# A change to a kernel

A Trainium2 kernel in raw Bass for eight cores. Each change is traced through the code before it is run; then its result is given, and at the end why.

## The inputs

From the reference program:

~~~python
D_MODEL = 1024
BATCH = 8
SEQ = 2048
DEPTH = 1
DEC_BATCH = 128
DEC_SEQ = 1
PAST_LEN = 16384
PAGE_SIZE = 128
POOL_WINDOWS = (2, 4, 8, 16)
N_POOL_GROUPS = len(POOL_WINDOWS)
POOL_WIDTH = D_MODEL // 2
POOL_GROUP = POOL_WIDTH // N_POOL_GROUPS
POOL_STATE = max(POOL_WINDOWS) - 1
GMLP_WIDTH = D_MODEL // 2
N_GMLP_GROUPS = 4
GMLP_GROUP = GMLP_WIDTH // N_GMLP_GROUPS
CHUNK = 128
D_FF = -(-8 * D_MODEL // (3 * 256)) * 256
IN_WIDTH = POOL_WIDTH + 2 * GMLP_WIDTH + 2 * D_MODEL
EPS = 1e-6
kernel_name = "pool_gmlp_gated_hybrid_step"
def setup_inputs(seed: int = 0) -> dict:
    key = jax.random.key(seed)
    ks = jax.random.split(key, 20)
    f32 = jnp.float32
    def nrm(k, shape, scale):
        return jax.random.normal(k, shape, f32) * scale
    def gain(k, shape):
        return 1.0 + 0.02 * jax.random.normal(k, shape, f32)
    return {
        "x_prompt": nrm(ks[0], (BATCH, SEQ, D_MODEL), 1.0),
        "x_sample": nrm(ks[1], (DEC_BATCH, DEC_SEQ, D_MODEL), 1.0),
        "state_pool": nrm(ks[2], (DEPTH, DEC_BATCH, POOL_STATE, POOL_WIDTH), 1.0),
        "w_in": nrm(ks[3], (DEPTH, D_MODEL, IN_WIDTH), D_MODEL ** -0.5),
        "g_mix": gain(ks[4], (DEPTH, D_MODEL)),
        "w_pool": nrm(ks[5], (DEPTH, N_POOL_GROUPS, POOL_GROUP, POOL_GROUP), POOL_GROUP ** -0.5),
        "s_pool": gain(ks[6], (DEPTH, POOL_WIDTH)),
        "w_s": nrm(ks[7], (DEPTH, N_GMLP_GROUPS, CHUNK, CHUNK), CHUNK ** -0.5),
        "b_s": gain(ks[8], (DEPTH, N_GMLP_GROUPS, CHUNK)),
        "g_v": gain(ks[9], (DEPTH, GMLP_WIDTH)),
        "w_pool_out": nrm(ks[10], (DEPTH, POOL_WIDTH, D_MODEL), POOL_WIDTH ** -0.5),
        "w_gmlp_out": nrm(ks[11], (DEPTH, GMLP_WIDTH, D_MODEL), GMLP_WIDTH ** -0.5),
        "w_out": nrm(ks[12], (DEPTH, D_MODEL, D_MODEL), D_MODEL ** -0.5),
        "g_ffn": gain(ks[13], (DEPTH, D_MODEL)),
        "w_gate": nrm(ks[14], (DEPTH, D_MODEL, D_FF), D_MODEL ** -0.5),
        "w_up": nrm(ks[15], (DEPTH, D_MODEL, D_FF), D_MODEL ** -0.5),
        "w_down": nrm(ks[16], (DEPTH, D_FF, D_MODEL), D_FF ** -0.5),
        "g_final": gain(ks[17], (D_MODEL,)),
    }
~~~

## The kernel

This version passes the check below. Parts that the changes do not touch are left out, as marked.

~~~python
import numpy as np
from contextlib import ExitStack
import concourse.bass as bass
import concourse.mybir as mybir
from concourse.bass_utils import run_bass_kernel_spmd
F32 = mybir.dt.float32
BF16 = mybir.dt.bfloat16
AF = mybir.ActivationFunctionType
ALU = mybir.AluOpType
D = 1024
DFF = 2816
NF = DFF // 128
SEQ = 2048
NSMP = 16
NCORES = 8
TPS = 1024
NSUP = SEQ // TPS
TW = TPS + NSMP
EPS = 1e-6
NSLOT = 4
SLOT_ELEMS = 4096
NBANK = 8
ENGS = ('sp', 'pool', 'act', 'dve', 'pe')
class Prog:
    def __init__(self):
        self.streams = {e: [] for e in ENGS}
        self.seq = {e: 0 for e in ENGS}
        self.waited = {e: {} for e in ENGS}
        self.lw = {}
        self.rd = {}
        self.dcnt = {}
    def _deps(self, eng, reads, writes):
        deps = []
        for r in reads:
            t = self.lw.get(r)
            if t is not None:
                deps.append(t)
        for w in writes:
            t = self.lw.get(w)
            if t is not None:
                deps.append(t)
            deps.extend(self.rd.get(w, ()))
        need = {}
        for (sk, val, peng) in deps:
            if peng == 'pe' and eng == 'pe':
                continue
            if self.waited[eng].get(sk, 0) >= val:
                continue
            if need.get(sk, 0) < val:
                need[sk] = val
        for sk, val in need.items():
            self.waited[eng][sk] = val
        return list(need.items())
    def _commit(self, tok, reads, writes):
        for r in reads:
            self.rd.setdefault(r, []).append(tok)
        for w in writes:
            self.lw[w] = tok
            self.rd[w] = []
    def op(self, eng, fn, reads=(), writes=()):
        waits = self._deps(eng, reads, writes)
        self.seq[eng] += 1
        sk = 'E_' + eng
        tok = (sk, self.seq[eng], eng)
        self._commit(tok, reads, writes)
        self.streams[eng].append((waits, fn, sk, 1))
        return tok
    def dma(self, q, fn, sk, reads=(), writes=()):
        waits = self._deps(q, reads, writes)
        self.dcnt[sk] = self.dcnt.get(sk, 0) + 16
        tok = (sk, self.dcnt[sk], None)
        self._commit(tok, reads, writes)
        self.streams[q].append((waits, fn, sk, 16))
        return tok
    def wait_all(self, eng, sks):
        waits = [(sk, self.dcnt[sk]) for sk in sks if self.dcnt.get(sk, 0) > 0]
        self.streams[eng].append((waits, None, None, 0))
    def sem_keys(self):
        keys = ['E_' + e for e in ('pool', 'act', 'dve', 'pe')]
        keys += sorted(self.dcnt.keys())
        return keys
    def run(self, eng, e, sems):
        for (waits, fn, sk, inc) in self.streams[eng]:
            for (wk, val) in waits:
                e.wait_ge(sems[wk], val)
            if fn is None:
                continue
            ins = fn(e)
            ins.then_inc(sems[sk], inc)
def build_nc():
    nc = bass.Bass("TRN2", target_bir_lowering=False)
    def din(name, shape):
        return nc.dram_tensor(name, list(shape), F32, kind="ExternalInput").ap()
    def dout(name, shape):
        return nc.dram_tensor(name, list(shape), F32, kind="ExternalOutput").ap()
    xp = din("xp", [SEQ, D])
    xs = din("xs", [NSMP, D])
    st = din("st", [NSMP * 15, 512])
    w_in = din("w_in", [D, 3584])
    g_mix = din("g_mix", [1, D])
    w_pool = din("w_pool", [4, 128, 128])
    s_pool = din("s_pool", [1, 512])
    w_s = din("w_s", [4, 128, 128])
    b_s = din("b_s", [1, 512])
    g_v = din("g_v", [1, 512])
    w_po = din("w_po", [512, D])
    w_go = din("w_go", [512, D])
    w_out = din("w_out", [D, D])
    g_ffn = din("g_ffn", [1, D])
    w_gate = din("w_gate", [D, DFF])
    w_up = din("w_up", [D, DFF])
    w_down = din("w_down", [DFF, D])
    g_fin = din("g_fin", [1, D])
    c_ident = din("c_ident", [128, 128])
    c_mask = din("c_mask", [128, 128])
    c_invcnt = din("c_invcnt", [128, 64])
    c_sel = din("c_sel", [120, 128])
    yp = dout("yp", [SEQ, D])
    ys = dout("ys", [NSMP, D])
    npp = dout("npp", [15, 512])
    nps = dout("nps", [NSMP, 15, 512])
    nvs = dout("nvs", [NSMP, 512])
    win_v = w_in.rearrange("(k p) m -> p k m", p=128)
    wpo_v = w_po.rearrange("(k p) m -> p k m", p=128)
    wgo_v = w_go.rearrange("(k p) m -> p k m", p=128)
    wout_v = w_out.rearrange("(k p) m -> p k m", p=128)
    wgate_v = w_gate.rearrange("(k p) m -> p k m", p=128)
    wup_v = w_up.rearrange("(k p) m -> p k m", p=128)
    wdown_v = w_down.rearrange("(f p) m -> p f m", p=128)
    st3 = st.rearrange("(b k) c -> b k c", k=15)
    es = ExitStack()
    with es:
        def sb(name, shape, dt):
            return es.enter_context(nc.sbuf_tensor(name, list(shape), dt))
        def ps(name, shape, dt):
            return es.enter_context(nc.psum_tensor(name, list(shape), dt))
        xbuf = sb("xbuf", [128, 9, D], F32)
        hT = sb("hT", [128, 8, TW], BF16)
        ovl = sb("ovl", [128, 25408], BF16)
        AB = sb("AB", [128, 2, 16 + TPS], F32)
        shr = sb("shr", [128, 2 * (16 + TPS)], F32)
# ... lines 142 to 146 left out
        AB_RES = [('ab', a_, k_) for a_ in range(2) for k_ in ('h', 0, 1, 2)]
        SHR_RES = ['t1', 't2'] + [('gab', a_, b_) for a_ in range(2) for b_ in range(2)]
        xstage_res = [AB_RES, AB_RES, SHR_RES, SHR_RES]
        ring = sb("ring", [128, NSLOT, SLOT_ELEMS], BF16)
        gmix_rep = sb("gmix_rep", [128, D], F32)
        gffn_rep = sb("gffn_rep", [128, D], F32)
        gfin_rep = sb("gfin_rep", [128, D], F32)
        gv_rep = sb("gv_rep", [128, 512], F32)
        ident_f = sb("ident_f", [128, 128], F32)
        ident_b = sb("ident_b", [128, 128], BF16)
        mask_f = sb("mask_f", [128, 128], F32)
        invcnt = sb("invcnt", [128, 4, 16], F32)
        sel = sb("sel", [120, 2, 4, 16], F32)
        stb = sb("stb", [120, 2, 512], F32)
        spT = sb("spT", [128, 4], F32)
        w00rep = sb("w00rep", [128, 4], F32)
        b0rep = sb("b0rep", [128, 4], F32)
        wpool_b = sb("wpool_b", [128, 4, 128], BF16)
        ws_nat = sb("ws_nat", [128, 4, 128], BF16)
        wsT = sb("wsT", [128, 4, 128], BF16)
        bs_rep = sb("bs_rep", [128, 4, 128], BF16)
        mhalf = sb("mhalf", [128, 1], F32)
        NCOL = 96
        ss = sb("ss", [128, NCOL], F32)
        ms = sb("ms", [128, NCOL], F32)
        rs = sb("rs", [128, NCOL], F32)
        halo = sb("halo", [128, 4, 16], F32)
        aTs = sb("aTs", [128, 4, 16], F32)
        stmp = sb("stmp", [128, 16], F32)
        tmp16 = sb("tmp16", [128, 16], F32)
        hb = sb("hb", [128, 2, D], BF16)
        junk = sb("junk", [128, 2, D], BF16)
        ftmp = sb("ftmp", [128, 2, 512], F32)
        gab = shr[:, 0:2048].rearrange("p (a b c) -> p a b c", a=2, b=2)
        vout = sb("vout", [16, 512], F32)
        nppbuf = sb("nppbuf", [16, 512], F32)
        npsbuf = sb("npsbuf", [16, 512], F32)
        o = 0
        pooled = ovl[:, o:o + 4 * TW].rearrange("p (g t) -> p g t", g=4); o += 4 * TW
        paT = ovl[:, o:o + 4 * TW].rearrange("p (g t) -> p g t", g=4); o += 4 * TW
        vtok = ovl[:, o:o + 9 * 512].rearrange("p (n c) -> p n c", n=9); o += 9 * 512
        sgT = ovl[:, o:o + 4 * TW].rearrange("p (g t) -> p g t", g=4); o += 4 * TW
        mergedT = ovl[:, o:o + 8 * TW].rearrange("p (g t) -> p g t", g=8); o += 8 * TW
        assert o <= 25408
        actT = ovl[:, 0:NF * TW].rearrange("p (f t) -> p f t", f=NF)
        PS = [ps("ps%d" % i, [128, 512], F32) for i in range(NBANK)]
        PSB = [p[:, :].bitcast(BF16).rearrange("p (k t) -> p k t", k=8) for p in PS]
        P = Prog()
        state = {'bank': 0, 'col': 0, 'hb': 0, 'ft': 0, 'ga': 0, 'cp': 0, 'jk': 0, 'yb': 0}
        held = set()
        def bank():
            while True:
                b = state['bank']
                state['bank'] = (b + 1) % NBANK
                if b not in held:
                    return b
        def newcol():
            c = state['col']
            state['col'] += 1
            assert c < NCOL
            return c
        def nxt(key, n):
            v = state[key]
            state[key] = (v + 1) % n
            return v
        def slot_view(slot, off, k, m):
            return ring[:, slot, off:off + k * m].rearrange("p (k m) -> p k m", k=k)
        blocks = []
        carry = {}
        for s in range(NSUP):
            for cb in (2, 0, 1):
                blocks.append([(0, 8, 512, win_v[:, :, cb * 512:(cb + 1) * 512])])
            for q in range(4):
                blocks.append([(0, 8, 256, win_v[:, :, 1536 + q * 256:1536 + (q + 1) * 256]),
                               (2048, 8, 256, win_v[:, :, 2560 + q * 256:2560 + (q + 1) * 256])])
                blocks.append([(0, 4, 256, wpo_v[:, :, q * 256:(q + 1) * 256]),
                               (1024, 4, 256, wgo_v[:, :, q * 256:(q + 1) * 256])])
            for half in range(2):
                blocks.append([(0, 8, 512, wout_v[:, :, half * 512:(half + 1) * 512])])
            for j in range(NF // 2):
                blocks.append([(0, 8, 256, wgate_v[:, :, j * 256:(j + 1) * 256]),
                               (2048, 8, 256, wup_v[:, :, j * 256:(j + 1) * 256])])
            for (f0, nf) in ((0, 6), (6, 8), (14, 8)):
                for half in range(2):
                    blocks.append([(0, nf, 512, wdown_v[:, f0:f0 + nf, half * 512:(half + 1) * 512])])
        rstate = {'issued': 0, 'next': 0}
        def ring_issue(j):
            slot = j % NSLOT
            for pi, (off, k, m, src) in enumerate(blocks[j]):
                dst = slot_view(slot, off, k, m)
                P.dma('pool',
                      (lambda e, dst=dst, src=src: e.dma_start(out=dst, in_=src)),
                      'w%d' % slot, reads=(), writes=[('ring', slot, pi)])
            fin = ('w%d' % slot, P.dcnt['w%d' % slot], None)
            for pi in range(len(blocks[j])):
                P.lw[('ring', slot, pi)] = fin
            rstate['issued'] = j + 1
        def ring_next():
            j = rstate['next']
            rstate['next'] += 1
            assert j < rstate['issued']
            slot = j % NSLOT
            return j, slot, [('ring', slot, 0), ('ring', slot, 1)]
        def ring_release(j):
            if j + NSLOT < len(blocks):
                assert rstate['issued'] == j + NSLOT
                ring_issue(j + NSLOT)
        cres = []
        def cdma(q, dst, src, res, noncontig=False, own=None):
            def fn(e, dst=dst, src=src):
                if noncontig:
                    with nc.allow_non_contiguous_dma(reason="tiny constant"):
                        return e.dma_start(out=dst, in_=src)
                return e.dma_start(out=dst, in_=src)
            if own is not None:
                P.dma(q, fn, own, reads=(), writes=[res])
                return
            sk = {'sp': 'cst', 'act': 'csta', 'pool': 'cstp'}[q]
            P.dma(q, fn, sk, reads=(), writes=[res])
            cres.append((sk, res))
        def xload(sidx, slot):
            R = 128 if slot < 8 else NSMP
            src = xp[sidx * TPS + slot * 128:sidx * TPS + (slot + 1) * 128, :] if slot < 8 else xs[:, :]
            P.dma('sp', (lambda e: e.dma_start(out=xbuf[:R, slot, :], in_=src)),
                  'x%d' % slot, reads=(), writes=[('x', slot, 0), ('x', slot, 1)])
        cdma('act', gmix_rep[:, :], g_mix[0:1, :].partition_broadcast(128), 'gmix', own='c_gmix')
        for slot in range(4):
            xload(0, slot)
        cdma('pool', ident_b[:, :], c_ident[:, :], 'ident_b', own='c_idb')
        for slot in range(4, 9):
            xload(0, slot)
        cdma('act', ident_f[:, :], c_ident[:, :], 'ident_f')
        cdma('act', mask_f[:, :], c_mask[:, :], 'mask_f')
        cdma('act', invcnt[:, :, :], c_invcnt.rearrange("p (g t) -> p g t", g=4), 'invcnt')
        cdma('act', sel[:, :, :, :], c_sel.rearrange("p (h g t) -> p h g t", h=2, g=4), 'sel')
        cdma('act', stb[:, 0, :], st[0:120, :], 'stb')
        cdma('act', stb[:, 1, :], st[120:240, :], 'stb1')
        cdma('sp', spT[:, :], s_pool.rearrange("o (g p) -> p (o g)", p=128), 'spT', True)
        cdma('sp', gv_rep[:, :], g_v[0:1, :].partition_broadcast(128), 'gv')
        cdma('sp', w00rep[:, :], w_s[:, 0, 0:1].rearrange("g o -> o g").partition_broadcast(128), 'w00', True)
        cdma('sp', b0rep[:, :], b_s.rearrange("o (g i) -> o g i", g=4)[:, :, 0].partition_broadcast(128), 'b0', True)
        def late_pool_consts():
            cdma('pool', wpool_b[:, :, :], w_pool.rearrange("g c d -> c g d"), 'wpool', own='c_wpool')
            cdma('pool', ws_nat[:, :, :], w_s.rearrange("g i j -> i g j"), 'ws_nat', own='c_wsnat')
            cdma('pool', bs_rep[:, :, :].rearrange("p g i -> p (g i)"), b_s[0:1, :].partition_broadcast(128),
                 'bs_rep', own='c_bsrep')
            for j in range(1, NSLOT):
                ring_issue(j)
        cdma('sp', gffn_rep[:, :], g_ffn[0:1, :].partition_broadcast(128), 'gffn')
        cdma('sp', gfin_rep[:, :], g_fin[0:1, :].partition_broadcast(128), 'gfin')
        for (sk, res) in cres:
            P.lw[res] = (sk, P.dcnt[sk], None)
        ring_issue(0)
        P.dma('sp', lambda e: e.dma_start(out=nps[:, 0:14, :], in_=st3[:, 1:15, :]), 'omisc')
        P.op('dve', lambda e: e.memset(ss[:, :], 0.0), writes=[('ss', c) for c in range(NCOL)])
        P.op('dve', lambda e: e.memset(mhalf[:, :], -0.5), writes=['mhalf'])
        def mm_group(out, lhs_fn, rhs_fn, n):
            def fn(e):
                ins = None
                for i in range(n):
                    ins = e.matmul(out=out, lhsT=lhs_fn(i), rhs=rhs_fn(i), start=(i == 0), stop=(i == n - 1))
                return ins
            return fn
        def rstd_stages(src_ap, R, width, src_res):
            k = newcol()
            def st_sq():
                ji = nxt('jk', 2)
                P.op('act', lambda e: e.activation(out=junk[:R, ji, 0:width], in_=src_ap, func=AF.Square,
                                                   accum_out=ss[:R, k:k + 1]),
                     reads=list(src_res), writes=[('ss', k), ('junk', ji)])
            def st_rs():
                P.op('dve', lambda e: e.tensor_scalar(out=ms[:R, k:k + 1], in0=ss[:R, k:k + 1],
                                                      scalar1=1.0 / width, scalar2=EPS,
                                                      op0=ALU.mult, op1=ALU.add),
                     reads=[('ss', k)], writes=[('ms', k)])
                P.op('pool', lambda e: e.tensor_tensor(out=rs[:R, k:k + 1], in0=ms[:R, k:k + 1],
                                                       in1=mhalf[:R, 0:1], op=ALU.pow),
                     reads=[('ms', k), 'mhalf'], writes=[('rs', k)])
            return k, st_sq, st_rs
        def rstd_chain(src_ap, R, width, src_res):
            k, a, b = rstd_stages(src_ap, R, width, src_res)
            a()
            b()
            return k
        def norm_stages(slot, R, col0, grep, gres, copy_eng=None, src=None, src_res=None):
            xres = [('x', slot, 0), ('x', slot, 1)] if src_res is None else list(src_res)
            xsrc = xbuf[:R, slot, :] if src is None else src
            k, st_sq, st_rs = rstd_stages(xsrc, R, D, xres)
            box = {}
            def st_h():
                hi = nxt('hb', 2)
                box['hi'] = hi
                P.op('dve', lambda e: e.scalar_tensor_tensor(out=hb[:R, hi, :], in0=xsrc,
                                                             scalar=rs[:R, k:k + 1], in1=grep[:R, :],
                                                             op0=ALU.mult, op1=ALU.mult),
                     reads=xres + [('rs', k), gres], writes=[('hb', hi)])
            def st_tr():
                hi = box['hi']
                b = bank()
                def trf(e):
                    ins = None
                    for kc in range(8):
                        ins = e.transpose(out=PSB[b][:, kc, :R], in_=hb[:R, hi, kc * 128:(kc + 1) * 128],
                                          identity=ident_b[:R, :R])
                    return ins
                P.op('pe', trf, reads=[('hb', hi), 'ident_b'], writes=[('ps', b)])
                src = PSB[b][:, :, :R]
                dst = hT[:, :, col0:col0 + R]
                ce = copy_eng if copy_eng is not None else 'act'
                if ce == 'act':
                    P.op('act', lambda e: e.activation(out=dst, in_=src, func=AF.Copy),
                         writes=[('hT', slot, 0), ('hT', slot, 1), ('ps', b)])
                else:
                    P.op('dve', lambda e: e.tensor_copy(out=dst, in_=src),
                         writes=[('hT', slot, 0), ('hT', slot, 1), ('ps', b)])
            return [st_sq, st_rs, st_h, st_tr]
        def pipeline(steps, lags):
            n = len(steps)
            for i in range(n + max(lags)):
                for si in range(len(lags)):
                    t = i - lags[si]
                    if 0 <= t < n:
                        steps[t][si]()
        def hT_res(tl):
            r = []
            for t in tl:
                r += [('hT', t, 0), ('hT', t, 1)]
            return r
        def ws_prep():
            wb_ = bank()
            def ws_tr(e):
                ins = None
                for g in range(4):
                    ins = e.transpose(out=PSB[wb_][:, g, :], in_=ws_nat[:, g, :], identity=ident_b[:, :])
                return ins
            P.op('pe', ws_tr, reads=['ws_nat', 'ident_b'], writes=[('ps', wb_)])
            for g in range(4):
                P.op('dve', lambda e, g=g: e.tensor_tensor(out=wsT[:, g, :], in0=PSB[wb_][:, g, :], in1=mask_f[:, :],
                                                           op=ALU.mult),
                     reads=['mask_f'], writes=[('wsT', g), ('ps', wb_)])
        for s in range(NSUP):
# ... lines 388 to 396 left out
            wv = slot_view(cslot, 0, 8, 512)
            def c_tile(slot, R, col0, wv=wv, cres_=cres_):
                b = bank()
                P.op('pe', mm_group(PS[b][:R, :],
                                    lambda i, col0=col0, R=R: hT[:, i, col0:col0 + R],
                                    lambda i, wv=wv: wv[:, i, :], 8),
                     reads=cres_ + hT_res([slot]), writes=[('ps', b)])
                fi = nxt('ft', 2)
                P.op('act', lambda e, b=b, fi=fi, R=R: e.activation(out=ftmp[:R, fi, :], in_=PS[b][:R, :],
                                                                   func=AF.Gelu_apprx_tanh),
                     reads=[], writes=[('ftmp', fi), ('ps', b)])
                k = rstd_chain(ftmp[:R, fi, :], R, 512, [('ftmp', fi)])
                if slot < 8:
                    P.op('dve', lambda e, fi=fi, R=R, k=k, slot=slot: e.scalar_tensor_tensor(
                        out=vtok[:R, slot, :], in0=ftmp[:R, fi, :], scalar=rs[:R, k:k + 1], in1=gv_rep[:R, :],
                        op0=ALU.mult, op1=ALU.mult),
                         reads=[('ftmp', fi), ('rs', k), 'gv'], writes=[('vtok', slot)])
                else:
                    P.op('dve', lambda e, fi=fi, R=R, k=k: e.scalar_tensor_tensor(
                        out=vout[:R, :], in0=ftmp[:R, fi, :], scalar=rs[:R, k:k + 1], in1=gv_rep[:R, :],
                        op0=ALU.mult, op1=ALU.mult),
                         reads=[('ftmp', fi), ('rs', k), 'gv'], writes=['vout'])
                    P.op('dve', lambda e, R=R, slot=slot: e.tensor_copy(out=vtok[:R, slot, :], in_=vout[:R, :]),
                         reads=['vout'], writes=[('vtok', slot)])
                    P.dma('sp', lambda e: e.dma_start(out=nvs[:, :], in_=vout[:NSMP, :]), 'omisc', reads=['vout'])
            if s == 0:
                pipeline([norm_stages(slot, R, col0, gmix_rep, 'gmix') for (slot, R, col0) in tts],
                         [0, 1, 2, 3])
                late_pool_consts()
            if s == 0:
                for (slot, R, col0) in tts:
                    c_tile(slot, R, col0)
                ws_prep()
            else:
                nsd = carry['nsd45']
                for c_ in (0, 1):
                    c_tile(*tts[c_])
                for t_ in (6, 7):
                    nsd[t_][3]()
                for (slot, R, col0) in tts[2:]:
                    c_tile(slot, R, col0)
            ring_release(cj)
            bj, bslot, bres = ring_next()
            wv = slot_view(bslot, 0, 8, 512)
            b4_list = []
            deferred_ops = []
            npp_pending = []
            for g in range(4):
# ... lines 445 to 449 left out
                else:
                    P.op('dve', lambda e, ai=ai, g=g: e.tensor_copy(out=AB[:, ai, 0:16], in_=halo[:, g, :]),
                         reads=[('halo', g)], writes=[('ab', ai, 'h')])
                for ci, (c0, W, tl) in enumerate(nts):
                    b = bank()
                    P.op('pe', mm_group(PS[b][:, :W],
                                        lambda i, g=g, wv=wv: wv[:, i, g * 128:(g + 1) * 128],
                                        lambda i, c0=c0, W=W: hT[:, i, c0:c0 + W], 8),
                         reads=bres + hT_res(tl), writes=[('ps', b)])
                    Wp = min(W, TPS - c0)
                    P.op('act', lambda e, b=b, ai=ai, c0=c0, W=Wp: e.activation(
                        out=AB[:, ai, 16 + c0:16 + c0 + W], in_=PS[b][:, :W], func=AF.Copy),
                         reads=[], writes=[('ab', ai, ci), ('ps', b)])
                    if Wp < W:
                        P.op('act', lambda e, b=b, g=g, Wp=Wp, W=W: e.activation(
                            out=aTs[:, g, :], in_=PS[b][:, Wp:W], func=AF.Copy),
                             reads=[], writes=[('aTs', g), ('ps', b)])
                while npp_pending:
                    npp_pending.pop(0)()
                def pool_chain(g=g, w=w, ai=ai, abres=abres, defer=False):
                    def OP(*a_, **k_):
                        if defer:
                            deferred_ops.append(lambda: P.op(*a_, **k_))
                        else:
                            P.op(*a_, **k_)
                    L = TPS
                    A = AB[:, ai, :]
                    OP('dve', lambda e, A=A: e.tensor_tensor(out=t1[:, 1:16 + L], in0=A[:, 1:16 + L],
                                                               in1=A[:, 0:15 + L], op=ALU.add),
                         reads=abres, writes=['t1'])
                    if g >= 1:
                        OP('dve', lambda e: e.tensor_tensor(out=t2[:, 3:16 + L], in0=t1[:, 3:16 + L],
                                                              in1=t1[:, 1:14 + L], op=ALU.add),
                             reads=['t1'], writes=['t2'])
                    if g >= 2:
# ... lines 485 to 508 left out
                        def npp_ops(A=A, g=g, abres=abres):
                            b = bank()
                            P.op('pe', lambda e: e.transpose(out=PS[b][:15, 0:128], in_=A[:, L + 1:L + 16],
                                                             identity=ident_f[:, :]),
                                 reads=abres + ['ident_f'], writes=[('ps', b)])
                            P.op('act', lambda e: e.activation(out=nppbuf[:15, g * 128:(g + 1) * 128],
                                                               in_=PS[b][:15, 0:128], func=AF.Copy),
                                 reads=[], writes=[('nppbuf', g), ('ps', b)])
# ... lines 517 to 553 left out
                def atr(e, b=b):
                    ins = None
                    for g in range(4):
                        ins = e.transpose(out=PS[b][:NSMP, g * 128:(g + 1) * 128], in_=aTs[:, g, :],
                                          identity=ident_f[:, :])
                    return ins
# ... lines 560 to 581 left out
                    def spat(e, bS=bS, g=g, ptl=ptl):
                        ins = None
                        for j, tslot in enumerate(ptl):
                            ins = e.matmul(out=PS[bS][:, j * 128:(j + 1) * 128],
                                           lhsT=vtok[:, tslot, g * 128:(g + 1) * 128], rhs=wsT[:, g, :],
                                           start=True, stop=True)
                        return ins
# ... lines 589 to 622 left out
            for q in range(4):
# ... lines 624 to 629 left out
                for dl in range(2):
                    d = 2 * q + dl
                    for (c0, W, tl) in nts:
# ... lines 633 to 648 left out
                        P.op('pe', mm_group(PS[bP][:, :W],
                                            lambda i, dl=dl, pow_=pow_: pow_[:, i, dl * 128:(dl + 1) * 128],
                                            lambda i, c0=c0, W=W: paT[:, i, c0:c0 + W], 4),
                             reads=fres + [('paT', gg, c0) for gg in range(4)], writes=[('ps', bP)])
                        P.op('dve', lambda e, bP=bP, gi=gi, W=W: e.tensor_tensor(
                            out=gab[:, gi, 0, :W], in0=gab[:, gi, 0, :W], in1=PS[bP][:, :W], op=ALU.mult),
                             reads=[('gab', gi, 0)], writes=[('gab', gi, 0), ('ps', bP)])
                        P.op('pe', mm_group(PS[bQ][:, :W],
                                            lambda i, dl=dl, gow=gow: gow[:, i, dl * 128:(dl + 1) * 128],
                                            lambda i, c0=c0, W=W: sgT[:, i, c0:c0 + W], 4),
                             reads=fres + [('sgT', gg, c0) for gg in range(4)], writes=[('ps', bQ)])
                        P.op('dve', lambda e, bQ=bQ, gi=gi, W=W: e.tensor_tensor(
                            out=gab[:, gi, 1, :W], in0=gab[:, gi, 1, :W], in1=PS[bQ][:, :W], op=ALU.mult),
                             reads=[('gab', gi, 1)], writes=[('gab', gi, 1), ('ps', bQ)])
                        P.op('dve', lambda e, gi=gi, d=d, c0=c0, W=W: e.tensor_tensor(
                            out=mergedT[:, d, c0:c0 + W], in0=gab[:, gi, 0, :W], in1=gab[:, gi, 1, :W], op=ALU.add),
                             reads=[('gab', gi, 0), ('gab', gi, 1)], writes=[('mergedT', d, c0)])
                ring_release(ej)
                ring_release(fj)
            def h_mm(gw, uw, hres, fl, c0, W, tl):
                bG = bank(); bU = bank()
                P.op('pe', mm_group(PS[bG][:, :W],
                                    lambda i: gw[:, i, fl * 128:(fl + 1) * 128],
                                    lambda i: hT[:, i, c0:c0 + W], 8),
                     reads=hres + hT_res(tl), writes=[('ps', bG)])
                P.op('pe', mm_group(PS[bU][:, :W],
                                    lambda i: uw[:, i, fl * 128:(fl + 1) * 128],
                                    lambda i: hT[:, i, c0:c0 + W], 8),
                     reads=hres + hT_res(tl), writes=[('ps', bU)])
                return bG, bU
            def h_evac(f, c0, W, bG, bU):
                fi = nxt('ft', 2)
                P.op('act', lambda e: e.activation(out=ftmp[:, fi, :W], in_=PS[bG][:, :W], func=AF.Silu),
                     reads=[], writes=[('ftmp', fi), ('ps', bG)])
                P.op('dve', lambda e: e.tensor_tensor(
                    out=actT[:, f, c0:c0 + W], in0=ftmp[:, fi, :W], in1=PS[bU][:, :W], op=ALU.mult),
                     reads=[('ftmp', fi)], writes=[('actT', f, c0), ('ps', bU)])
# ... lines 686 to 694 left out
            for (slot, R, col0) in tts:
                def st_mm(slot=slot, R=R, col0=col0):
                    c0n = chunk_of[slot]
                    for half in range(2):
# ... lines 699 to 707 left out
                ns = norm_stages(slot, R, col0, gffn_rep, 'gffn', copy_eng='act')
                def st0(st_mm=st_mm, sq=ns[0]):
                    st_mm()
                    sq()
# ... lines 712 to 744 left out
            for bk, (f0, nf) in enumerate(fgroups[:2]):
                for half in range(2):
# ... lines 747 to 755 left out
                    for (slot, R, col0) in tts:
                        def st_mm(slot=slot, R=R, col0=col0, wv=wv, ires=ires, half=half, f0=f0, nf=nf):
                            c0n = chunk_of[slot]
                            b = bank()
# ... lines 760 to 788 left out
            for (slot, R, col0) in (tts[4:] + tts[:4]):
                def st_mm(slot=slot, R=R, col0=col0, f0=f0, nf=nf, wvs_=wvs_, iress=iress):
                    c0n = chunk_of[slot]
                    for half in range(2):
# ... lines 793 to 804 left out
                def st0(st_mm=st_mm, st_sq=st_sq):
                    st_mm()
                    st_sq()
# ... lines 808 to 845 left out
            ring_release(ij1)
        P.wait_all('sp', ['o0', 'o1', 'o2', 'o3', 'o4', 'omisc'])
        sems = {}
        for key in P.sem_keys():
            sems[key] = es.enter_context(nc.semaphore(key))
        with nc.Block() as block:
            @block.sync
            def _(e):
                P.run('sp', e, sems)
            @block.gpsimd
            def _(e):
                P.run('pool', e, sems)
            @block.scalar
            def _(e):
                P.run('act', e, sems)
            @block.vector
            def _(e):
                P.run('dve', e, sems)
            @block.tensor
            def _(e):
                P.run('pe', e, sems)
    return nc
def _consts():
    ident = np.eye(128, dtype=np.float32)
    mask = np.triu(np.ones((128, 128), dtype=np.float32))
    invcnt = np.zeros((128, 4, 16), dtype=np.float32)
    sel = np.zeros((120, 2, 4, 16), dtype=np.float32)
    for g in range(4):
        w = 2 ** (g + 1)
        for t in range(16):
            invcnt[:, g, t] = 1.0 / min(w, t + 1)
        for bl in range(8):
            for k in range(15):
                if k >= 16 - w:
                    for h in range(2):
                        sel[bl * 15 + k, h, g, 8 * h + bl] = 1.0 / w
    return ident, mask, invcnt.reshape(128, 64), sel.reshape(120, 128)
_NC_CACHE = {}
def kernel(x_prompt, x_sample, state_pool, w_in, g_mix, w_pool, s_pool, w_s, b_s, g_v,
           w_pool_out, w_gmlp_out, w_out, g_ffn, w_gate, w_up, w_down, g_final):
    f = lambda a: np.ascontiguousarray(np.asarray(a, dtype=np.float32))
    if 'nc' not in _NC_CACHE:
        _NC_CACHE['nc'] = build_nc()
    nc = _NC_CACHE['nc']
    ident, mask, invcnt, sel = _consts()
    x_prompt = f(x_prompt); x_sample = f(x_sample); state_pool = f(state_pool)
    shared = {
        "w_in": f(w_in)[0], "g_mix": f(g_mix).reshape(1, D), "w_pool": f(w_pool)[0],
        "s_pool": f(s_pool).reshape(1, 512), "w_s": f(w_s)[0], "b_s": f(b_s).reshape(1, 512),
        "g_v": f(g_v).reshape(1, 512), "w_po": f(w_pool_out)[0], "w_go": f(w_gmlp_out)[0],
        "w_out": f(w_out)[0], "g_ffn": f(g_ffn).reshape(1, D), "w_gate": f(w_gate)[0],
        "w_up": f(w_up)[0], "w_down": f(w_down)[0], "g_fin": f(g_final).reshape(1, D),
        "c_ident": ident, "c_mask": mask, "c_invcnt": invcnt, "c_sel": sel,
    }
    in_maps = []
    for c in range(NCORES):
        m = dict(shared)
        m["xp"] = x_prompt[c]
        m["xs"] = np.ascontiguousarray(x_sample[c * NSMP:(c + 1) * NSMP, 0, :])
        m["st"] = np.ascontiguousarray(state_pool[0, c * NSMP:(c + 1) * NSMP].reshape(NSMP * 15, 512))
        in_maps.append(m)
    res = run_bass_kernel_spmd(nc, in_maps, core_ids=list(range(NCORES)))
    rr = res.results
    y_prompt = np.stack([rr[c]["yp"] for c in range(NCORES)], axis=0).astype(np.float32)
    y_sample = np.concatenate([rr[c]["ys"] for c in range(NCORES)], axis=0).reshape(128, 1, D).astype(np.float32)
    new_pool_prompt = np.stack([rr[c]["npp"] for c in range(NCORES)], axis=0)[None].astype(np.float32)
    new_pool_sample = np.concatenate([rr[c]["nps"] for c in range(NCORES)], axis=0)[None].astype(np.float32)
    new_v_sample = np.concatenate([rr[c]["nvs"] for c in range(NCORES)], axis=0).reshape(1, 128, 1, 512).astype(np.float32)
    return (y_prompt, y_sample, new_pool_prompt, new_pool_sample, new_v_sample)
~~~

## The check

Each version is built for the chip and then run in the instruction-level simulator with its race detector on. The run must end, and the outputs must be finite and agree with the reference within bounds. A version can fail by a data race, a semaphore race, a deadlock, NaN or inf, wrong values, a read of memory that it has not written, or a refusal by the build. The simulator fills memory that was never written with NaN and refuses most reads of bytes that still belong to an earlier tile. The race detector takes semaphore waits and drains, with what follows from them, as order. Queue order serves between TensorE's matmuls and transposes, except in the row-tile case below; on another engine it does not order a compute instruction's write after an earlier compute instruction's read, whatever the distance. It also counts as data races, when nothing orders them, two engines on one PSUM bank and 32-partition quadrant, reads included; two matmuls from different row tiles of one tiling mode into one bank and quadrant; and two Pool instructions in which different Q7 cores both read or both write the same 16 partitions, the cores being counted from each operand's start partition. A wait on an engine's compute instruction covers its earlier compute instructions. Most reads of SBUF or PSUM bytes last written under another tensor's name are refused, padding included.

## Change 1, to the kernel above

~~~diff
--- before.py
+++ after.py
@@ -21,6 +21,23 @@
 SLOT_ELEMS = 4096
 NBANK = 8
 ENGS = ('sp', 'pool', 'act', 'dve', 'pe')
+def _wblocks():
+    out = []
+    for cb in (2, 0, 1):
+        out.append([('w_in', 8, cb * 512, 512)])
+    for q in range(4):
+        out.append([('w_in', 8, 1536 + q * 256, 256), ('w_in', 8, 2560 + q * 256, 256)])
+        out.append([('w_po', 4, q * 256, 256), ('w_go', 4, q * 256, 256)])
+    for half in range(2):
+        out.append([('w_out', 8, half * 512, 512)])
+    for j in range(NF // 2):
+        out.append([('w_gate', 8, j * 256, 256), ('w_up', 8, j * 256, 256)])
+    for (f0, nf) in ((0, 6), (6, 8), (14, 8)):
+        for half in range(2):
+            out.append([('w_down%d' % f0, nf, half * 512, 512)])
+    return out
+WBLOCKS = _wblocks()
+WTOT = 128 * sum(k * m for blk in WBLOCKS for (_, k, _, m) in blk)
 class Prog:
     def __init__(self):
         self.streams = {e: [] for e in ENGS}
@@ -96,20 +113,14 @@
     xp = din("xp", [SEQ, D])
     xs = din("xs", [NSMP, D])
     st = din("st", [NSMP * 15, 512])
-    w_in = din("w_in", [D, 3584])
+    wpk = din("wpk", [1, WTOT])
     g_mix = din("g_mix", [1, D])
     w_pool = din("w_pool", [4, 128, 128])
     s_pool = din("s_pool", [1, 512])
     w_s = din("w_s", [4, 128, 128])
     b_s = din("b_s", [1, 512])
     g_v = din("g_v", [1, 512])
-    w_po = din("w_po", [512, D])
-    w_go = din("w_go", [512, D])
-    w_out = din("w_out", [D, D])
     g_ffn = din("g_ffn", [1, D])
-    w_gate = din("w_gate", [D, DFF])
-    w_up = din("w_up", [D, DFF])
-    w_down = din("w_down", [DFF, D])
     g_fin = din("g_fin", [1, D])
     c_ident = din("c_ident", [128, 128])
     c_mask = din("c_mask", [128, 128])
@@ -120,13 +131,6 @@
     npp = dout("npp", [15, 512])
     nps = dout("nps", [NSMP, 15, 512])
     nvs = dout("nvs", [NSMP, 512])
-    win_v = w_in.rearrange("(k p) m -> p k m", p=128)
-    wpo_v = w_po.rearrange("(k p) m -> p k m", p=128)
-    wgo_v = w_go.rearrange("(k p) m -> p k m", p=128)
-    wout_v = w_out.rearrange("(k p) m -> p k m", p=128)
-    wgate_v = w_gate.rearrange("(k p) m -> p k m", p=128)
-    wup_v = w_up.rearrange("(k p) m -> p k m", p=128)
-    wdown_v = w_down.rearrange("(f p) m -> p f m", p=128)
     st3 = st.rearrange("(b k) c -> b k c", k=15)
     es = ExitStack()
     with es:
@@ -188,6 +192,7 @@
         sgT = ovl[:, o:o + 4 * TW].rearrange("p (g t) -> p g t", g=4); o += 4 * TW
         mergedT = ovl[:, o:o + 8 * TW].rearrange("p (g t) -> p g t", g=8); o += 8 * TW
         assert o <= 25408
+        vg = ovl[:, 12 * TW + 9 * 512:12 * TW + 9 * 512 + 8 * 1024].bitcast(F32).rearrange("p (n c) -> p n c", n=8)
         actT = ovl[:, 0:NF * TW].rearrange("p (f t) -> p f t", f=NF)
         PS = [ps("ps%d" % i, [128, 512], F32) for i in range(NBANK)]
         PSB = [p[:, :].bitcast(BF16).rearrange("p (k t) -> p k t", k=8) for p in PS]
@@ -211,35 +216,23 @@
             return v
         def slot_view(slot, off, k, m):
             return ring[:, slot, off:off + k * m].rearrange("p (k m) -> p k m", k=k)
-        blocks = []
+        offs = []
+        o_ = 0
+        for blk in WBLOCKS:
+            e_ = sum(k * m for (_, k, _, m) in blk)
+            offs.append((o_, e_))
+            o_ += 128 * e_
+        blocks = offs * NSUP
         carry = {}
-        for s in range(NSUP):
-            for cb in (2, 0, 1):
-                blocks.append([(0, 8, 512, win_v[:, :, cb * 512:(cb + 1) * 512])])
-            for q in range(4):
-                blocks.append([(0, 8, 256, win_v[:, :, 1536 + q * 256:1536 + (q + 1) * 256]),
-                               (2048, 8, 256, win_v[:, :, 2560 + q * 256:2560 + (q + 1) * 256])])
-                blocks.append([(0, 4, 256, wpo_v[:, :, q * 256:(q + 1) * 256]),
-                               (1024, 4, 256, wgo_v[:, :, q * 256:(q + 1) * 256])])
-            for half in range(2):
-                blocks.append([(0, 8, 512, wout_v[:, :, half * 512:(half + 1) * 512])])
-            for j in range(NF // 2):
-                blocks.append([(0, 8, 256, wgate_v[:, :, j * 256:(j + 1) * 256]),
-                               (2048, 8, 256, wup_v[:, :, j * 256:(j + 1) * 256])])
-            for (f0, nf) in ((0, 6), (6, 8), (14, 8)):
-                for half in range(2):
-                    blocks.append([(0, nf, 512, wdown_v[:, f0:f0 + nf, half * 512:(half + 1) * 512])])
         rstate = {'issued': 0, 'next': 0}
         def ring_issue(j):
             slot = j % NSLOT
-            for pi, (off, k, m, src) in enumerate(blocks[j]):
-                dst = slot_view(slot, off, k, m)
-                P.dma('pool',
-                      (lambda e, dst=dst, src=src: e.dma_start(out=dst, in_=src)),
-                      'w%d' % slot, reads=(), writes=[('ring', slot, pi)])
-            fin = ('w%d' % slot, P.dcnt['w%d' % slot], None)
-            for pi in range(len(blocks[j])):
-                P.lw[('ring', slot, pi)] = fin
+            off, ne = blocks[j]
+            dst = ring[:, slot, 0:ne]
+            src = wpk[0:1, off:off + 128 * ne].rearrange("o (p e) -> (o p) e", p=128)
+            P.dma('pool',
+                  (lambda e, dst=dst, src=src: e.dma_start(out=dst, in_=src, max_dma_last_dim=8192)),
+                  'w%d' % slot, reads=(), writes=[('ring', slot, 0), ('ring', slot, 1)])
             rstate['issued'] = j + 1
         def ring_next():
             j = rstate['next']
@@ -270,36 +263,35 @@
             P.dma('sp', (lambda e: e.dma_start(out=xbuf[:R, slot, :], in_=src)),
                   'x%d' % slot, reads=(), writes=[('x', slot, 0), ('x', slot, 1)])
         cdma('act', gmix_rep[:, :], g_mix[0:1, :].partition_broadcast(128), 'gmix', own='c_gmix')
-        for slot in range(4):
+        for slot in range(9):
             xload(0, slot)
         cdma('pool', ident_b[:, :], c_ident[:, :], 'ident_b', own='c_idb')
-        for slot in range(4, 9):
-            xload(0, slot)
-        cdma('act', ident_f[:, :], c_ident[:, :], 'ident_f')
-        cdma('act', mask_f[:, :], c_mask[:, :], 'mask_f')
-        cdma('act', invcnt[:, :, :], c_invcnt.rearrange("p (g t) -> p g t", g=4), 'invcnt')
-        cdma('act', sel[:, :, :, :], c_sel.rearrange("p (h g t) -> p h g t", h=2, g=4), 'sel')
-        cdma('act', stb[:, 0, :], st[0:120, :], 'stb')
-        cdma('act', stb[:, 1, :], st[120:240, :], 'stb1')
-        cdma('sp', spT[:, :], s_pool.rearrange("o (g p) -> p (o g)", p=128), 'spT', True)
-        cdma('sp', gv_rep[:, :], g_v[0:1, :].partition_broadcast(128), 'gv')
-        cdma('sp', w00rep[:, :], w_s[:, 0, 0:1].rearrange("g o -> o g").partition_broadcast(128), 'w00', True)
-        cdma('sp', b0rep[:, :], b_s.rearrange("o (g i) -> o g i", g=4)[:, :, 0].partition_broadcast(128), 'b0', True)
+        ring_issue(0)
         def late_pool_consts():
+            cdma('pool', ws_nat[:, :, :], w_s.rearrange("g i j -> i g j"), 'ws_nat', own='c_wsnat')
+            ring_issue(1)
             cdma('pool', wpool_b[:, :, :], w_pool.rearrange("g c d -> c g d"), 'wpool', own='c_wpool')
-            cdma('pool', ws_nat[:, :, :], w_s.rearrange("g i j -> i g j"), 'ws_nat', own='c_wsnat')
             cdma('pool', bs_rep[:, :, :].rearrange("p g i -> p (g i)"), b_s[0:1, :].partition_broadcast(128),
                  'bs_rep', own='c_bsrep')
-            for j in range(1, NSLOT):
+            for j in range(2, NSLOT):
                 ring_issue(j)
-        cdma('sp', gffn_rep[:, :], g_ffn[0:1, :].partition_broadcast(128), 'gffn')
-        cdma('sp', gfin_rep[:, :], g_fin[0:1, :].partition_broadcast(128), 'gfin')
-        for (sk, res) in cres:
-            P.lw[res] = (sk, P.dcnt[sk], None)
-        ring_issue(0)
+        cdma('sp', gv_rep[:, :], g_v[0:1, :].partition_broadcast(128), 'gv', own='c_gv')
+        cdma('sp', mask_f[:, :], c_mask[:, :], 'mask_f', own='c_mask')
+        cdma('sp', invcnt[:, :, :], c_invcnt.rearrange("p (g t) -> p g t", g=4), 'invcnt', own='c_inv')
+        cdma('sp', sel[:, :, :, :], c_sel.rearrange("p (h g t) -> p h g t", h=2, g=4), 'sel', own='c_sel')
+        cdma('sp', stb[:, 0, :], st[0:120, :], 'stb', own='c_stb0')
+        cdma('sp', stb[:, 1, :], st[120:240, :], 'stb1', own='c_stb1')
+        cdma('sp', ident_f[:, :], c_ident[:, :], 'ident_f', own='c_idf')
+        cdma('sp', spT[:, :], s_pool.rearrange("o (g p) -> p (o g)", p=128), 'spT', True, own='c_sp')
+        cdma('sp', w00rep[:, :], w_s[:, 0, 0:1].rearrange("g o -> o g").partition_broadcast(128), 'w00', True, own='c_w00')
+        cdma('sp', b0rep[:, :], b_s.rearrange("o (g i) -> o g i", g=4)[:, :, 0].partition_broadcast(128), 'b0', True, own='c_b0')
+        cdma('sp', gffn_rep[:, :], g_ffn[0:1, :].partition_broadcast(128), 'gffn', own='c_gffn')
+        cdma('sp', gfin_rep[:, :], g_fin[0:1, :].partition_broadcast(128), 'gfin', own='c_gfin')
         P.dma('sp', lambda e: e.dma_start(out=nps[:, 0:14, :], in_=st3[:, 1:15, :]), 'omisc')
+        P.op('dve', lambda e: e.memset(mhalf[:, :], -0.5), writes=['mhalf'])
+        P.op('act', lambda e: e.activation(out=tmp16[:, 0:1], in_=mhalf[:, 0:1], func=AF.Gelu_apprx_tanh),
+             reads=['mhalf'], writes=['tmp16'])
         P.op('dve', lambda e: e.memset(ss[:, :], 0.0), writes=[('ss', c) for c in range(NCOL)])
-        P.op('dve', lambda e: e.memset(mhalf[:, :], -0.5), writes=['mhalf'])
         def mm_group(out, lhs_fn, rhs_fn, n):
             def fn(e):
                 ins = None
@@ -419,14 +411,62 @@
                     P.op('dve', lambda e, R=R, slot=slot: e.tensor_copy(out=vtok[:R, slot, :], in_=vout[:R, :]),
                          reads=['vout'], writes=[('vtok', slot)])
                     P.dma('sp', lambda e: e.dma_start(out=nvs[:, :], in_=vout[:NSMP, :]), 'omisc', reads=['vout'])
+            v_sq, v_rest = [], []
             if s == 0:
-                pipeline([norm_stages(slot, R, col0, gmix_rep, 'gmix') for (slot, R, col0) in tts],
-                         [0, 1, 2, 3])
-                late_pool_consts()
-            if s == 0:
-                for (slot, R, col0) in tts:
-                    c_tile(slot, R, col0)
-                ws_prep()
+                kv = [newcol() for _ in range(9)]
+                def v_src(slot, R):
+                    return (vg[:, slot, :], ('vg', slot)) if slot < 8 else (ftmp[:R, 0, :], ('ftmp', 0))
+                def head_stages(slot, R, col0):
+                    ns = norm_stages(slot, R, col0, gmix_rep, 'gmix', copy_eng=('dve' if slot % 2 else 'act'))
+                    vs, vres = v_src(slot, R)
+                    def st_c():
+                        b = bank()
+                        P.op('pe', mm_group(PS[b][:R, :], lambda i: hT[:, i, col0:col0 + R],
+                                            lambda i: wv[:, i, :], 8),
+                             reads=cres_ + hT_res([slot]), writes=[('ps', b)])
+                        P.op('act', lambda e: e.activation(out=vs, in_=PS[b][:R, :], func=AF.Gelu_apprx_tanh),
+                             reads=[], writes=[vres, ('ps', b)])
+                    def sq():
+                        ji = nxt('jk', 2)
+                        P.op('act', lambda e: e.activation(out=junk[:R, ji, 0:512], in_=vs, func=AF.Square,
+                                                           accum_out=ss[:R, kv[slot]:kv[slot] + 1]),
+                             reads=[vres], writes=[('ss', kv[slot]), ('junk', ji)])
+                    v_sq.append(sq)
+                    return ns + [st_c]
+                def v_tail(lo, hi):
+                    ka, kb = kv[lo], kv[hi - 1] + 1
+                    P.op('dve', lambda e: e.tensor_scalar(out=ms[:, ka:kb], in0=ss[:, ka:kb], scalar1=1.0 / 512,
+                                                          scalar2=EPS, op0=ALU.mult, op1=ALU.add),
+                         reads=[('ss', k_) for k_ in range(ka, kb)], writes=[('ms', k_) for k_ in range(ka, kb)])
+                    P.op('pool', lambda e: e.tensor_tensor(out=rs[:, ka:kb], in0=ms[:, ka:kb],
+                                                           in1=mhalf[:, 0:1].to_broadcast([128, kb - ka]), op=ALU.pow),
+                         reads=[('ms', k_) for k_ in range(ka, kb)] + ['mhalf'],
+                         writes=[('rs', k_) for k_ in range(ka, kb)])
+                    for slot in range(lo, hi):
+                        k = kv[slot]
+                        if slot < 8:
+                            P.op('dve', lambda e, slot=slot, k=k: e.scalar_tensor_tensor(
+                                out=vtok[:, slot, :], in0=vg[:, slot, :], scalar=rs[:, k:k + 1], in1=gv_rep[:, :],
+                                op0=ALU.mult, op1=ALU.mult),
+                                 reads=[('vg', slot), ('rs', k), 'gv'], writes=[('vtok', slot)])
+                        else:
+                            P.op('dve', lambda e, k=k: e.scalar_tensor_tensor(
+                                out=vout[:, :], in0=ftmp[:NSMP, 0, :], scalar=rs[:NSMP, k:k + 1], in1=gv_rep[:NSMP, :],
+                                op0=ALU.mult, op1=ALU.mult),
+                                 reads=[('ftmp', 0), ('rs', k), 'gv'], writes=['vout'])
+                            P.op('pool', lambda e: e.tensor_copy(out=vtok[:NSMP, 8, :], in_=vout[:, :]),
+                                 reads=['vout'], writes=[('vtok', 8)])
+                            P.dma('sp', lambda e: e.dma_start(out=nvs[:, :], in_=vout[:, :]), 'omisc', reads=['vout'])
+                hsteps = [head_stages(slot, R, col0) for (slot, R, col0) in tts]
+                lags = [0, 0, 1, 2, 3]
+                for i_ in range(len(hsteps) + 3):
+                    for si_ in (0, 1, 2, 4, 3):
+                        t_ = i_ - lags[si_]
+                        if 0 <= t_ < len(hsteps):
+                            hsteps[t_][si_]()
+                    if i_ == 2:
+                        late_pool_consts()
+                v_rest = [(3, lambda: v_tail(0, 4)), (8, lambda: v_tail(4, 9)), (9, ws_prep)]
             else:
                 nsd = carry['nsd45']
                 for c_ in (0, 1):
@@ -464,6 +504,12 @@
                         P.op('act', lambda e, b=b, g=g, Wp=Wp, W=W: e.activation(
                             out=aTs[:, g, :], in_=PS[b][:, Wp:W], func=AF.Copy),
                              reads=[], writes=[('aTs', g), ('ps', b)])
+                    it_ = g * len(nts) + ci
+                    if it_ < len(v_sq):
+                        v_sq[it_]()
+                    for (at_, fn_) in v_rest:
+                        if at_ == it_:
+                            fn_()
                 while npp_pending:
                     npp_pending.pop(0)()
                 def pool_chain(g=g, w=w, ai=ai, abres=abres, defer=False):
@@ -662,7 +708,8 @@
                              reads=[('gab', gi, 1)], writes=[('gab', gi, 1), ('ps', bQ)])
                         P.op('dve', lambda e, gi=gi, d=d, c0=c0, W=W: e.tensor_tensor(
                             out=mergedT[:, d, c0:c0 + W], in0=gab[:, gi, 0, :W], in1=gab[:, gi, 1, :W], op=ALU.add),
-                             reads=[('gab', gi, 0), ('gab', gi, 1)], writes=[('mergedT', d, c0)])
+                             reads=[('gab', gi, 0), ('gab', gi, 1)],
+                             writes=[('mergedT', d, c0)] + ([('vg', t_) for t_ in range(8)] if s == 0 else []))
                 ring_release(ej)
                 ring_release(fj)
             def h_mm(gw, uw, hres, fl, c0, W, tl):
@@ -889,12 +936,18 @@
     nc = _NC_CACHE['nc']
     ident, mask, invcnt, sel = _consts()
     x_prompt = f(x_prompt); x_sample = f(x_sample); state_pool = f(state_pool)
+    wd = f(w_down)[0]
+    mats = {"w_in": f(w_in)[0], "w_po": f(w_pool_out)[0], "w_go": f(w_gmlp_out)[0], "w_out": f(w_out)[0],
+            "w_gate": f(w_gate)[0], "w_up": f(w_up)[0],
+            "w_down0": wd[0:768], "w_down6": wd[768:1792], "w_down14": wd[1792:2816]}
+    packed = np.concatenate([
+        np.concatenate([mats[n][:, c:c + m].reshape(k, 128, m).transpose(1, 0, 2).reshape(128, k * m)
+                        for (n, k, c, m) in blk], axis=1).reshape(-1)
+        for blk in WBLOCKS]).reshape(1, WTOT)
     shared = {
-        "w_in": f(w_in)[0], "g_mix": f(g_mix).reshape(1, D), "w_pool": f(w_pool)[0],
+        "wpk": packed, "g_mix": f(g_mix).reshape(1, D), "w_pool": f(w_pool)[0],
         "s_pool": f(s_pool).reshape(1, 512), "w_s": f(w_s)[0], "b_s": f(b_s).reshape(1, 512),
-        "g_v": f(g_v).reshape(1, 512), "w_po": f(w_pool_out)[0], "w_go": f(w_gmlp_out)[0],
-        "w_out": f(w_out)[0], "g_ffn": f(g_ffn).reshape(1, D), "w_gate": f(w_gate)[0],
-        "w_up": f(w_up)[0], "w_down": f(w_down)[0], "g_fin": f(g_final).reshape(1, D),
+        "g_v": f(g_v).reshape(1, 512), "g_ffn": f(g_ffn).reshape(1, D), "g_fin": f(g_final).reshape(1, D),
         "c_ident": ident, "c_mask": mask, "c_invcnt": invcnt, "c_sel": sel,
     }
     in_maps = []
~~~

### Trace

1. Hunks in order.
 - `_wblocks`, `WBLOCKS`, `WTOT`: host table of 30 weight blocks per pass.
 - `din` calls: seven weight inputs replaced by `wpk [1, WTOT]`; their rearranged views removed.
 - `vg`: a new fp32 view in `ovl`, over the bytes of `mergedT`.
 - `blocks`, `ring_issue`: one DMA per slot, semaphore `w0..w3`, 16 per block instead of 32 for two-part blocks.
 - Constants: most move to `sp` with a semaphore each; `ring_issue(0)` comes early; the `cres` fix-up loop goes; a Gelu warm-up writes `tmp16`.
 - Head of pass 0: `head_stages`, `st_c`, `v_sq`, `v_tail` replace `c_tile` for s=0.
 - g loop: `v_sq` and `v_rest` are called by `it_`.
 - mergedT add: also writes the `vg` keys when s is 0.
 - Host: `packed` is built.

2. Packing. Block 0 is ('w_in', 8, 1024, 512): 128 rows of 4096 elements. The host lays k outer and m inner in each row, and `slot_view(slot, 0, 8, 512)` reads k*512+m. Two-part blocks put the second part at 8*256=2048, or at 4*256=1024 for w_po/w_go, which are the old offsets. The down blocks slice rows 0:768, 768:1792 and 1792:2816, giving k of 6, 8 and 8. `offs` advances by 128*e_, and both sides walk the same list. This agrees at the first block, a middle one and the last.

3. Ring waits. `ring_issue(j)` writes ('ring', slot, 0) and ('ring', slot, 1) with one token: 16 for the first block in a slot, 32 for the second. `ring_next` returns both keys, so a reader waits for the full count. A reissue waits on the PE readers through `rd`. The cast fp32 to bf16 is issued from Pool, which the Trainium skill's DMA page requires for a cast. Closed by `writes=[('ring', slot, 0), ('ring', slot, 1)]`.

4. `vg` bytes. TW is 1040. pooled ends at 4160, paT at 8320, vtok at 12928, sgT at 17088, mergedT at 25408. `vg` starts at 12480+4608=17088 and takes 8192, ending at 25280. The byte start 34176 is a multiple of 4. It overlaps only mergedT (and later actT). Does the first mergedT write run over a `vg` still being read? The add lists all eight ('vg', t_) as writes at s=0, so it waits on the ACT squares and the DVE reads. That closes it; actT is written after mergedT has been used in the same pass.

5. Constants. Each own-semaphore `cdma` counts 16 on its own key, and readers of 'gv', 'mask_f' and the rest wait on it. No shared count remains, so the removed loop has nothing to repair. The warm-up reads `mhalf` after the DVE memset, with `reads=['mhalf']`.

6. Firing of the deferred work. A matmul fills at most 512 fp32 columns and TW is 1040, so pass 0 has at least three chunks; the `ab` keys 0, 1, 2 name three. `it_` then runs 0..11. `v_sq` fires at 0..8, `v_tail(0, 4)` at 3 after square 3, `v_tail(4, 9)` at 8 after square 8, and `ws_prep` at 9. kv is columns 0..8, contiguous. For column 8 the rows above 16 hold the memset zero, so the wide `ms` and `rs` operations read written bytes. `to_broadcast` on Pool is an SBUF operand. These places hold.

7. Pipeline order. Lags are [0, 0, 1, 2, 3]: tile t is squared at i=t, scaled at t+1, transposed at t+2 and multiplied at t+3. Two `hb` buffers and their keys cover this. `late_pool_consts()` runs at i_=2, before the first `st_c` is recorded at i_=3.

8. Operands of `st_c`. The recorded function is `mm_group(PS[b][:R, :], lambda i: hT[:, i, col0:col0 + R], lambda i: wv[:, i, :], 8)`. `mm_group` only returns `fn`; `rhs_fn(i)` is called inside `fn(e)`, and `fn(e)` is called by `P.run` within `nc.Block()`, after the whole s loop has finished. Which names are fixed by then? `R`, `col0` and `slot` are parameters of `head_stages`, `b` is local to `st_c`, and `vs` is local to `head_stages`. `wv` is none of these. It is a local of `build_nc`, read through a closure cell. The removed path used `c_tile(slot, R, col0, wv=wv, cres_=cres_)`, which froze it in a default argument.

9. Value of `wv` when `P.run` starts. The same local is reassigned by `wv = slot_view(bslot, 0, 8, 512)` straight after the head, and again in pass 1. The later `def st_mm(..., wv=wv, ...)` in the `fgroups[:2]` loop shows one more assignment there, on left-out lines. Counting blocks: pass 1 starts at 30, its c block is 30, its b block is 31 (slot 3). The down blocks are 54..59, and the `fgroups[:2]` loop takes 54..57. The last of them, 57, sits in slot 57 % 4 = 1, with 8 rows of 512, so the shape is accepted. The left-out lines could alter the exact slot; the printed ones give slot 1, or slot 3 if only the b assignment counted. Block 0, the wanted weights, is in slot 0.

10. Does any wait cover the slot actually read? The reads list is evaluated at recording: `cres_` holds ('ring', 0, 0) and ('ring', 0, 1), so the matmul waits on `w0` >= 16 and on hT. Nothing earlier on PE waits on `w1` or `w3`: the transposes before it wait on `hb` and `ident_b`. The first PE wait on `w1` belongs to the b block, after all nine c tiles. Meanwhile Pool issues `ring_issue(1)` from `late_pool_consts`, and `ring_issue(3)` two blocks later; block 1 has no readers registered yet, so its DMA waits on nothing from PE. The PE read of ring slot 1 and the Pool-queue DMA write of slot 1 are unordered both ways.

11. Form of the failure. Pool puts DMA 1 after the pow of tile 2, and the first c matmul needs the 2 MiB source of block 0 landed. The likely timing has the write of slot 1 in flight when PE reads it, which is a data race. If PE came first, the bytes would be never written, with NaN; the missing order would still be there. Had the DMA always landed first, the values would be the columns of another block, thus wrong v.

12. Remaining places, briefly. The Pool `tensor_copy` into vtok slot 8 reads and writes SBUF on 16 partitions with 'vout' as key. The `ss` column of each square has the memset before it by ('ss', k). `nvs` reads `vout` under its key.

13. Weighing. The packing, the `vg` overlap and the semaphores hold. The late-bound `wv` in `st_c` is certain at emission: nine matmul groups read a ring slot other than the one they wait for. The absence of order with `ring_issue(1)` exists on every schedule, while the unwritten read depends on timing. The forecast is a data race on `ring` between PE and the weight DMA, with an unwritten read as the nearest alternative.

Verdict before the run: it fails with a data race (chance of passing: 4 in 100).

### Result

The version read memory that it had not written, or went out of bounds.

~~~text
RuntimeError: Attempt to read data for sbuf tensor ring (id: 12) accessed memory that's uninitialized
~~~

## Trying a fix

Steps 8 to 10 found this fault: the late-bound `wv` in `st_c`. The message's `sbuf tensor ring (id: 12)` is that read, from a slot not yet filled; step 11 names this outcome too. Binding `wv` in `head_stages`, called before the reassignment, restores block 0.

~~~diff
--- before.py
+++ after.py
@@ -417,5 +417,5 @@
                 def v_src(slot, R):
                     return (vg[:, slot, :], ('vg', slot)) if slot < 8 else (ftmp[:R, 0, :], ('ftmp', 0))
-                def head_stages(slot, R, col0):
+                def head_stages(slot, R, col0, wv=wv):
                     ns = norm_stages(slot, R, col0, gmix_rep, 'gmix', copy_eng=('dve' if slot % 2 else 'act'))
                     vs, vres = v_src(slot, R)
~~~

All nine `st_c` groups will read slot 0, whose `('ring', 0, 0)` and `('ring', 0, 1)` keys they already wait on, and `ring_issue(4)` waits for those reads. No bytes, counts or instructions are added. The other new lambdas that run after recording use parameters, defaults or names never rebound. A hidden fault could remain in the `vg` overlap, the use of `ftmp` or `tmp16` on left-out lines, or the moved constants; their printed keys look complete, so passing is likely. Chance of passing: 88 in 100.

The patched version passed the check.

The run confirms that binding `wv` lets this program pass the check; the patched version was not run on a chip. The default is fixed where `head_stages` is defined, so the patch cures the fault: the emitted matmuls themselves change, and no wait is added. It gives up no overlap and no part of the change. The printed closures show no other place to mend. The `vg` overlap and the moved constants were not tested alone.

## Why change 1 failed

The rule is that a Python closure reads its name when it is called, while a recorded wait keeps the keys it was given; the code shows both. The argument `wv=wv` of `c_tile` protected the earlier kernel.

The rule about unwritten memory comes from the check. A chip would be harmed (not run): nine matmul groups would use stale bytes or another block's weights, since the wrong slice is in the emitted instruction.

The trace in hindsight. Steps 8 to 10 reached the cause. Step 11 picked the wrong form: "The likely timing has the write of slot 1 in flight when PE reads it". That timing was assumed.

The printed order leaves room for the other case. `for si_ in (0, 1, 2, 4, 3)` records the c multiply of tile 0 before the transpose of tile 1, so only the transpose of tile 0 stands before it on PE. It needs block 0 and that tile's chain. `ring_issue(1)` stands on Pool behind block 0, the `pow` of tiles 0, 1 and 2, and the `ws_nat` load. These positions do not fix the timing, but they let PE come first, and the message shows that it met bytes with no data yet. Which slot the late view names rests on left-out lines; if it is slot 3, its load stands further back on Pool. Step 11 mentioned this case and expected NaN from it, although the check lists the read of unwritten memory as a failure of its own. Step 13 then ranked it second.

The race named in step 13 cannot arise in the patched version, where slot 0 is both read and waited for.

To carry over. When a tile function with default-bound arguments is rewritten as nested stages whose emitters run after all recording, check every name that the late lambdas read against its last assignment. If the view then points to a slot that the recorded wait does not cover, compare the queue positions of its first load and its first read, and keep both a race and an unwritten read open where those positions do not fix the timing.
